# A change to a kernel

A Trainium2 kernel in raw Bass. Each change is traced through the code before it is run; then its result is given, and at the end why.

## The reference

~~~python
import math
import jax
import jax.numpy as jnp
from jax import lax
import numpy as np
D_MODEL = 1024
BATCH = 1
SEQ = 512
DEPTH = 1
HEAD_DIM = 64
N_HEADS_SB = 8
N_HEADS_DIL = 8
D_SB = N_HEADS_SB * HEAD_DIM
D_DIL = N_HEADS_DIL * HEAD_DIM
D_MIX = D_SB + D_DIL
D_FF = 2816
DIL_CONFIGS = ((128, 1), (512, 4), (2048, 16))
BLOCK = 128
N_BUCKETS = 32
MAX_DISTANCE = 2048
N_MOD = 9
EPS = 1e-6
NEG_INF = -1e30
kernel_name = 'hybrid_stickbreak_dilated_macaron_adaln'
def rmsnorm(x, g):
    x32 = x.astype(jnp.float32)
    y = x32 * lax.rsqrt(jnp.mean(x32 * x32, axis=-1, keepdims=True) + EPS)
    return y.astype(x.dtype) * g
def modulate(x, g, shift, scale):
    return rmsnorm(x, g) * (1 + scale[:, None, :]) + shift[:, None, :]
def swiglu(h, w_gate, w_up, w_down):
    return (jax.nn.silu(h @ w_gate) * (h @ w_up)) @ w_down
def to_heads(a, n_heads):
    b, s, _ = a.shape
    return a.reshape(b, s, n_heads, HEAD_DIM).transpose(0, 2, 1, 3)
def from_heads(a):
    b, h, s, d = a.shape
    return a.transpose(0, 2, 1, 3).reshape(b, s, h * d)
def t5_causal_bucket(n):
    max_exact = N_BUCKETS // 2
    nf = np.maximum(n, 1).astype(np.float32)
    large = max_exact + (np.log(nf / max_exact) / math.log(MAX_DISTANCE / max_exact)
                         * (N_BUCKETS - max_exact)).astype(np.int32)
    large = np.minimum(large, N_BUCKETS - 1)
    return np.where(n < max_exact, n, large).astype(np.int32)
def stick_breaking_attention(q, k, v):
    b, h, s, dh = q.shape
    n_blk = s // BLOCK
    scale = dh ** -0.5
    key_pos = jnp.arange(s)
    def one_block(blk):
        qb = lax.dynamic_slice_in_dim(q, blk * BLOCK, BLOCK, axis=2)
        z = jnp.einsum('bhtd,bhsd->bhts', qb, k).astype(jnp.float32) * scale
        q_pos = blk * BLOCK + jnp.arange(BLOCK)
        causal = key_pos[None, :] < q_pos[:, None]
        log_not = jnp.where(causal, jax.nn.log_sigmoid(-z), 0.0)
        suffix = lax.cumsum(log_not, axis=3, reverse=True) - log_not
        w = jnp.where(causal, jnp.exp(jax.nn.log_sigmoid(z) + suffix), 0.0)
        return jnp.einsum('bhts,bhsd->bhtd', w.astype(v.dtype), v)
    out = lax.map(one_block, jnp.arange(n_blk))
    return out.transpose(1, 2, 0, 3, 4).reshape(b, h, s, dh)
def dilated_config(q, k, v, bias_table, window, dilation):
    b, h, s, dh = q.shape
    n_steps = window // dilation
    sub_len = s // dilation
    n_blk = -(-sub_len // BLOCK)
    pad = n_blk * BLOCK - sub_len
    def to_residue(a):
        a = a.reshape(b, h, sub_len, dilation, dh).transpose(0, 1, 3, 2, 4)
        a = jnp.pad(a, ((0, 0), (0, 0), (0, 0), (0, pad), (0, 0)))
        return a.reshape(b, h, dilation, n_blk, BLOCK, dh)
    def with_prev(a):
        prev = jnp.pad(a, ((0, 0), (0, 0), (0, 0), (1, 0), (0, 0), (0, 0)))[:, :, :, :-1]
        return jnp.concatenate([prev, a], axis=4)
    qr = to_residue(q)
    kb = with_prev(to_residue(k))
    vb = with_prev(to_residue(v))
    z = jnp.einsum('bhrnqd,bhrnkd->bhrnqk', qr, kb).astype(jnp.float32) * (dh ** -0.5)
    step = BLOCK + np.arange(BLOCK)[:, None] - np.arange(2 * BLOCK)[None, :]
    in_band = (step >= 0) & (step <= n_steps)
    has_prev = (np.arange(n_blk)[:, None, None] > 0) | (np.arange(2 * BLOCK)[None, None, :] >= BLOCK)
    valid = in_band[None] & has_prev
    bias = bias_table[t5_causal_bucket(np.arange(n_steps + 1) * dilation)]
    bias = bias[np.clip(step, 0, n_steps)].astype(jnp.float32)
    z = z + bias.transpose(2, 0, 1)[None, :, None, None]
    z = jnp.where(valid[None, None, None], z, NEG_INF)
    m = jnp.max(z, axis=-1, keepdims=True)
    e = jnp.exp(z - m)
    denom = jnp.sum(e, axis=-1)
    o = jnp.einsum('bhrnqk,bhrnkd->bhrnqd', e.astype(v.dtype), vb) / denom[..., None].astype(v.dtype)
    lse = m[..., 0] + jnp.log(denom)
    def from_residue(a):
        a = a.reshape(b, h, dilation, n_blk * BLOCK, a.shape[-1])[:, :, :, :sub_len]
        return a.transpose(0, 1, 3, 2, 4).reshape(b, h, s, a.shape[-1])
    return from_residue(o), from_residue(lse[..., None])[..., 0]
def dilated_attention(q, k, v, bias_table):
    outs, lses = [], []
    for window, dilation in DIL_CONFIGS:
        o, lse = dilated_config(q, k, v, bias_table, window, dilation)
        outs.append(o)
        lses.append(lse)
    alpha = jax.nn.softmax(jnp.stack(lses, axis=0), axis=0)
    return jnp.einsum('cbhs,cbhsd->bhsd', alpha.astype(q.dtype), jnp.stack(outs, axis=0))
def token_mixer(h, w_in, g_sb_out, g_dil_out, w_out, rel_bias):
    qkv = h @ w_in
    q_sb, k_sb, v_sb, q_dil, k_dil, v_dil = jnp.split(
        qkv, [D_SB, 2 * D_SB, 3 * D_SB, 3 * D_SB + D_DIL, 3 * D_SB + 2 * D_DIL], axis=-1)
    o_sb = stick_breaking_attention(to_heads(q_sb, N_HEADS_SB), to_heads(k_sb, N_HEADS_SB),
                                    to_heads(v_sb, N_HEADS_SB))
    o_dil = dilated_attention(to_heads(q_dil, N_HEADS_DIL), to_heads(k_dil, N_HEADS_DIL),
                              to_heads(v_dil, N_HEADS_DIL), rel_bias)
    o_sb = rmsnorm(o_sb, g_sb_out[:, None, :])
    o_dil = rmsnorm(o_dil, g_dil_out[:, None, :])
    o = jnp.concatenate([from_heads(o_sb), from_heads(o_dil)], axis=-1)
    return o @ w_out
def setup_inputs(seed: int = 0) -> dict:
    key = jax.random.key(seed)
    ks = jax.random.split(key, 20)
    f32 = jnp.float32
    def nrm(k, shape, scale):
        return jax.random.normal(k, shape, f32) * scale
    def gain(k, shape):
        return 1.0 + 0.05 * jax.random.normal(k, shape, f32)
    L, D = DEPTH, D_MODEL
    return {
        'x': nrm(ks[0], (BATCH, SEQ, D), 1.0),
        'c': nrm(ks[1], (BATCH, D), 1.0),
        'w_ada': nrm(ks[2], (L, D, N_MOD * D), 0.5 * D ** -0.5),
        'b_ada': nrm(ks[3], (L, N_MOD * D), 0.02),
        'g_ffn1': gain(ks[4], (L, D)),
        'w1_gate': nrm(ks[5], (L, D, D_FF), D ** -0.5),
        'w1_up': nrm(ks[6], (L, D, D_FF), D ** -0.5),
        'w1_down': nrm(ks[7], (L, D_FF, D), D_FF ** -0.5),
        'g_mix': gain(ks[8], (L, D)),
        'w_in': nrm(ks[9], (L, D, 3 * D_MIX), D ** -0.5),
        'g_sb_out': gain(ks[10], (L, N_HEADS_SB, HEAD_DIM)),
        'g_dil_out': gain(ks[11], (L, N_HEADS_DIL, HEAD_DIM)),
        'w_out': nrm(ks[12], (L, D_MIX, D), D_MIX ** -0.5),
        'rel_bias': nrm(ks[13], (N_BUCKETS, N_HEADS_DIL), 0.5),
        'g_ffn2': gain(ks[14], (L, D)),
        'w2_gate': nrm(ks[15], (L, D, D_FF), D ** -0.5),
        'w2_up': nrm(ks[16], (L, D, D_FF), D ** -0.5),
        'w2_down': nrm(ks[17], (L, D_FF, D), D_FF ** -0.5),
        'g_final': gain(ks[18], (D,)),
    }
def reference(x, c, w_ada, b_ada, g_ffn1, w1_gate, w1_up, w1_down, g_mix, w_in, g_sb_out,
              g_dil_out, w_out, rel_bias, g_ffn2, w2_gate, w2_up, w2_down, g_final):
    for l in range(DEPTH):
        mod = (jax.nn.silu(c) @ w_ada[l] + b_ada[l]).reshape(c.shape[0], N_MOD, D_MODEL)
        sh1, sc1, gt1, sh2, sc2, gt2, sh3, sc3, gt3 = [mod[:, i] for i in range(N_MOD)]
        h = modulate(x, g_ffn1[l], sh1, sc1)
        x = x + 0.5 * gt1[:, None, :] * swiglu(h, w1_gate[l], w1_up[l], w1_down[l])
        h = modulate(x, g_mix[l], sh2, sc2)
        x = x + gt2[:, None, :] * token_mixer(h, w_in[l], g_sb_out[l], g_dil_out[l], w_out[l], rel_bias)
        h = modulate(x, g_ffn2[l], sh3, sc3)
        x = x + 0.5 * gt3[:, None, :] * swiglu(h, w2_gate[l], w2_up[l], w2_down[l])
    return rmsnorm(x, g_final)
_drawn_inputs = setup_inputs
def setup_inputs(seed=0):
    import zlib
    import numpy as np
    out = dict(_drawn_inputs(seed))
    spreads = {}
    factors = {'g_ffn1': 7.683, 'g_mix': 3.881, 'g_sb_out': 26.643, 'g_dil_out': 26.973, 'g_ffn2': 7.951}
    for name, (base, spread) in spreads.items():
        noise = np.random.default_rng([zlib.crc32(name.encode()), seed]).standard_normal(out[name].shape)
        drawn = base * np.exp(spread * noise) if base else spread * noise
        out[name] = jnp.asarray(drawn.astype(out[name].dtype))
    for name, factor in factors.items():
        out[name] = (out[name] * factor).astype(out[name].dtype)
    return out
~~~

## The kernel

This version passes the check below. Parts that the changes do not touch are left out, as marked.

~~~python
import numpy as np
import concourse.bass as bass
from concourse import mybir
from contextlib import ExitStack
SEQ, D, D_FF, DH = 512, 1024, 2816, 64
P = 128
KC = D // P
FC = D_FF // P
NB = SEQ // P
PAIRS = 8
N_SB = 4
D_GRP = 512
EPS = 1e-6
NEG = -1e30
PACK = sum(SEQ - P * j for j in range(NB))
ROW = 640
ADA_FIRST, ADA_COLS = 8, 256
ADA_BLOCKS = 9 * D // ADA_COLS
ARENA = 2 * FC * SEQ
SLOT = 2048
def build(nc, x, c, w_ada, b_ada, g_ffn1, w1_gate, w1_up, w1_down, g_mix, w_in, g_sb_out, g_dil_out, w_out,
          rel_bias, g_ffn2, w2_gate, w2_up, w2_down, g_final, masks, onehot, bias_rows, bias_copies, out):
    f32, f32r, i32 = mybir.dt.float32, mybir.dt.float32r, mybir.dt.int32
    ALU = mybir.AluOpType
    ACT = mybir.ActivationFunctionType
    ds = bass.ds
    ctx = ExitStack()
    with ctx:
        def sb(name, shape, dt=f32):
            return ctx.enter_context(nc.sbuf_tensor(name, shape, dt))
        def sem(name):
            return ctx.enter_context(nc.semaphore(name))
        xT = sb("xT", [P, KC * SEQ])
        hh = sb("hh", [P, KC, SEQ], f32r)
        hl = sb("hl", [P, KC, SEQ], f32r)
        w_raw = sb("w_raw", [P, 2 * SLOT])
        w_hi = sb("w_hi", [P, 2 * SLOT], f32r)
        w_lo = sb("w_lo", [P, 2 * SLOT], f32r)
        ada = sb("ada", [P, 8, ADA_COLS])
        ada_acc = sb("ada_acc", [P, 2, ADA_COLS])
        sumsq = sb("sumsq", [P, NB])
        tmp = sb("tmp", [P, 5, SEQ])
        ident = sb("ident", [P, P])
        ones = sb("ones", [P, P])
        vecs = sb("vecs", [P, 120])
# ... lines 46 to 49 left out
        eps = sb("eps", [P, 2])
# ... lines 51 to 55 left out
        at = [0]
        def place(name, shape, dt=f32):
            size = 4 * int(np.prod(shape[1:]))
            assert at[0] + size <= 4 * ARENA
            at[0] += size
            return nc.alloc_sbuf_tensor_at(name, shape, dt, offset=arena_at + at[0] - size)
# ... lines 62 to 68 left out
        at[0] = 0
        guh = place("guh", [P, FC * SEQ], f32r)
        gul = place("gul", [P, FC * SEQ], f32r)
        at[0] = 0
# ... lines 73 to 79 left out
        E = [place("E0", [P, PACK]), place("E1", [P, PACK])]
        mh = [place("mh0", [P, PACK], f32r), place("mh1", [P, PACK], f32r)]
        ml = [place("ml0", [P, PACK], f32r), place("ml1", [P, PACK], f32r)]
        maskm = place("maskm", [P, 5, P])
        maskr = place("maskr", [P, 4, P], f32r)
        halves = maskm[:, 4, :]
        at[0] = 0
        o_nat = place("o_nat", [P, NB, D])
        sil = [tmp[:, 0, :], tmp[:, 1, :]]
        gut = [tmp[:, 2, :], tmp[:, 3, :]]
        ssum = tmp[:, 4, :]
        adaf = ada[:, :, :].rearrange("p t n -> p (t n)")
        tbl = [adaf[:, SEQ * n:SEQ * n + SEQ] for n in range(2)]
        ident_r, ntri, nones, negm = (maskr[:, n, :] for n in range(4))
        ps = ctx.enter_context(nc.psum_tensor("ps", [P, 8, SEQ], f32))
        def bank(n):
            return ps[:, n, :]
        B_Y, B_MOD, B_ST = (4, 5), 6, 7
        B_MOD0 = (4, 5, 6)
        B_Z, B_O, B_P = (0, 3), 6, 7
        B_OUT = (7, 0, 1, 2, 4, 5, 3, 6)
        def two(ap, b0):
            return [(ap[:, 0:512], bank(b0)),
                    (ap[:, 512:1280].rearrange("p (b n) -> p b n", b=2), ps[:, b0 + 1:b0 + 3, 0:384])]
        OFF = [0, 512, 896, 1152]
        PB = [(0, 0), (1, 0), (2, 0), (2, 256)]
        WID = [SEQ - P * j for j in range(NB)]
# ... lines 107 to 122 left out
        s_sq, s_ssum, s_stat, s_ln, s_rstd = (sem(n) for n in ("s_sq", "s_ssum", "s_stat", "s_ln", "s_rstd"))
        s_t, s_hh, s_hl = (sem(n) for n in ("s_t", "s_hh", "s_hl"))
        s_gate, s_sil, s_up, s_gu, s_guh, s_gul = (sem(n) for n in ("s_gate", "s_sil", "s_up", "s_gu", "s_guh", "s_gul"))
        s_half, s_y, s_xn = sem("s_half"), sem("s_y"), sem("s_xn")
# ... lines 127 to 131 left out
        s_tbl = [sem("s_tbl0"), sem("s_tbl1")]
        s_zt, s_nm, s_ex, s_rd, s_pn = (sem(n) for n in ("s_zt", "s_nm", "s_ex", "s_rd", "s_pn"))
        s_osq, s_ost, s_oln, s_ors, s_ot, s_oh, s_ol = (
            sem(n) for n in ("s_osq", "s_ost", "s_oln", "s_ors", "s_ot", "s_oh", "s_ol"))
        s_copies, s_ident = sem("s_copies"), sem("s_ident")
        s_fy, s_ft, s_fo, s_out = sem("s_fy"), sem("s_ft"), sem("s_fo"), sem("s_out")
        N_FFN1, N_DOWN1, N_OUT, N_FFN2, N_DOWN2 = 0, 11, 19, 21, 32
        GB, DB = FC // 2, KC
        ADA_LOOP = ADA_BLOCKS - ADA_FIRST
        ADA_DOWN = ADA_LOOP - 2 * GB
        H0 = 2 * N_SB
        Y_OUT, Y_FFN2 = KC, 2 * KC
        def X(ch):
            return xT[:, SEQ * ch:SEQ * ch + SEQ]
        def part(t, n):
            return t[:, OFF[n]:OFF[n] + WID[n]]
        block = ctx.enter_context(nc.Block())
        @block.sync
        def _(sp):
            wv = w_ada[0].rearrange("(t p) n -> p t n", p=P)
            def load_first(b):
                for m in range(2):
                    sp.dma_start(ada0[b][:, :, m, :], wv[:, :, m * D + P * b:m * D + P * b + P]).then_inc(s_ada0[b], 16)
            def load_ada(n):
                for e, free in enumerate((s_adah, s_adap)):
                    sp.wait_ge(free, n + 1)
                    sp.dma_start(ada[:, 4 * e:4 * e + 4, :], wv[:, 4 * e:4 * e + 4, ds((n + ADA_FIRST) * ADA_COLS, ADA_COLS)]
                                 ).then_inc(s_adal[e], 16)
            def load(name, n, src):
                s = slots[name]
                sp.wait_ge(s["split"], n + 1)
                t, cols = src.shape[1], src.shape[2]
                dst = s["raw"][:, 0:t * cols].rearrange("p (t n) -> p t n", t=t)
                sp.dma_start(dst, src).then_inc(s["loaded"], 16)
            def load_ffn(f, wg, wu, wd, n0, n1):
                g = wg[0].rearrange("(t p) n -> p t n", p=P)
                u = wu[0].rearrange("(t p) n -> p t n", p=P)
                d = wd[0].rearrange("(t p) n -> p t n", p=P)
                if f == 0:
                    sp.wait_ge(s_masks, 16)
                    sp.dma_start(x_nat[:], x[0].rearrange("(b p) d -> p b d", p=P)).then_inc(s_x, 16)
                    load_first(0)
                    load("A", n0, g[:, :, 0:256])
                    load_first(1)
                    load("B", n0, u[:, :, 0:256])
                    for b in range(2, ADA_FIRST):
                        load_first(b)
                    sp.wait_ge(s_browc, 2)
                    sp.dma_start(bias_rows, brow[0:8, :]).then_inc(s_browd, 16)
                    load_ada(0)
                    load_ada(1)
                with sp.Fori(1 - f, GB) as i:
                    load("A", n0 + i, g[:, :, ds(i * 256, 256)])
                    if f == 0:
                        load_ada(2 * i)
                    load("B", n0 + i, u[:, :, ds(i * 256, 256)])
                    if f == 0:
                        load_ada(2 * i + 1)
                with sp.Fori(0, ADA_DOWN) as m:
                    load("A", n1 + m, d[:, 0:11, ds(m * P, P)])
                    load("B", n1 + m, d[:, 11:22, ds(m * P, P)])
                    if f == 0:
                        load_ada(m + 2 * GB)
                for m in range(ADA_DOWN, DB):
                    load("A", n1 + m, d[:, 0:11, m * P:m * P + P])
                    load("B", n1 + m, d[:, 11:22, m * P:m * P + P])
# ... lines 198 to 206 left out
            def load_table(h):
                src = bass.AP(tensor=bias_copies.tensor, offset=(h - H0) * P * ROW + P - 1, ap=[[ROW - 1, P], [1, SEQ]])
                sp.dma_start(tbl[h % 2], src).then_inc(s_tbl[h % 2], 16)
            sp.wait_ge(s_copies, 16)
            sp.wait_ge(s_adap, ADA_LOOP + 1)
            load_table(H0)
            load_table(H0 + 1)
            for p in range(N_SB, PAIRS):
# ... lines 215 to 217 left out
                if p > N_SB:
                    for h in (2 * p, 2 * p + 1):
                        sp.wait_ge(s_nm, h - H0 - 1)
                        load_table(h)
            for name in "qkv":
                sp.wait_ge(slots[name]["split"], PAIRS + 1)
            wo = w_out[0].rearrange("(t p) n -> p t n", p=P)
            with sp.Fori(0, 2) as i:
                load("A", N_OUT + i, wo[:, :, ds(i * 512, 256)])
                load("B", N_OUT + i, wo[:, :, ds(i * 512 + 256, 256)])
            load_ffn(1, w2_gate, w2_up, w2_down, N_FFN2, N_DOWN2)
            ov = out[0].rearrange("(b p) d -> p b d", p=P)
            for n in range(4):
                sp.wait_ge(s_fo, 2 * n + 2)
                sp.dma_start(ov[:, :, 256 * n:256 * n + 256], o_nat[:, :, 256 * n:256 * n + 256]).then_inc(s_out, 16)
            sp.wait_ge(s_out, 64)
        ADA_POOL, ADA_DVE = (0, 1, 3, 5), (2, 4, 6, 7)
        @block.gpsimd
        def _(pool):
            pool.sem_inc(s_adah, 1)
            pool.sem_inc(s_adap, 1)
            nc.gpsimd.memset(rel[:], 1.0).then_inc(s_rel1, 1)
            nc.gpsimd.memset(ones[:], 1.0).then_inc(s_ones, 1)
            nc.gpsimd.memset(eps[:, 0:1], EPS).then_inc(s_eps, 1)
            nc.gpsimd.memset(eps[:, 1:2], 1.0).then_inc(s_eps, 1)
            tt = nc.gpsimd.tensor_tensor
            def times_c(a, t, n):
                return tt(a, a, csil[:, t:t + n].unsqueeze(2).broadcast_to([P, n, ADA_COLS]), ALU.mult)
            pool.wait_ge(s_csil, 1)
            for n, b in enumerate(ADA_POOL):
                pool.wait_ge(s_ada0[b], 32)
                a = ada0[b][:, :, :, :].rearrange("p t m n -> p t (m n)")
                times_c(a, 0, KC).then_inc(s_adax, 1)
                pool.wait_ge(s_adax, 2 * n + 1)
                tt(a[:, 0:4, :], a[:, 0:4, :], a[:, 4:8, :], ALU.add).then_inc(s_adax, 1)
                pool.wait_ge(s_adax, 2 * n + 2)
                tt(a[:, 0:2, :], a[:, 0:2, :], a[:, 2:4, :], ALU.add).then_inc(s_sump, 1)
            with pool.Fori(0, ADA_LOOP // 2) as i:
                for r in range(2):
                    n = 2 * i + r
                    acc = ada_acc[:, r, :]
                    for e in range(2):
                        a = ada[:, 4 * e:4 * e + 4, :]
                        pool.wait_ge(s_adal[e], 16 * n + 16)
                        times_c(a, 4 * e, 4).then_inc(s_adac, 1)
                        pool.wait_ge(s_adac, 5 * n + 2 * e + 1)
                        tt(a[:, 0:2, :], a[:, 0:2, :], a[:, 2:4, :], ALU.add).then_inc(s_adac, 1)
                        pool.wait_ge(s_adac, 5 * n + 2 * e + 2)
                        if e == 0:
                            pool.wait_ge(s_adam, n + 1)
                            tt(acc, a[:, 0, :], a[:, 1, :], ALU.add).then_inc(s_adah, 1)
                    tt(a[:, 0, :], a[:, 0, :], a[:, 1, :], ALU.add).then_inc(s_adac, 1)
                    pool.wait_ge(s_adac, 5 * n + 5)
                    pool.wait_ge(s_adah, n + 2)
                    tt(acc, acc, a[:, 0, :], ALU.add).then_inc(s_adap, 1)
            def lo(name, p):
                s = slots[name]
                pool.wait_ge(s["his"], p + 1)
                tt(s["lo"], s["raw"], s["hi"].bitcast(f32), ALU.subtract).then_inc(s["split"], 1)
            for name in "qkv":
                lo(name, 0)
            pool.wait_ge(s_stat, 1)
            nc.gpsimd.memset(vph[:].bitcast(f32), 0.0).then_inc(s_vz, 1)
            nc.gpsimd.memset(vpl[:].bitcast(f32), 0.0).then_inc(s_vz, 1)
            with pool.Fori(1, PAIRS) as p:
                for name in "qkv":
                    lo(name, p)
            lo("B", N_FFN2)
        @block.scalar
        def _(act):
            fn = nc.scalar.activation
            def hi(name, n):
                s = slots[name]
                act.wait_ge(s["loaded"], 16 * n + 16)
                fn(s["hi"], s["raw"], ACT.Copy).then_inc(s["his"], 1)
            parts = [(b_ada[0].rearrange("(r n) -> r n", n=P), 0, 72), (c[0].rearrange("(r n) -> r n", n=P), 72, 8),
                     (g_ffn1[0].rearrange("(r n) -> r n", n=P), 80, 8), (g_mix[0].rearrange("(r n) -> r n", n=P), 88, 8),
# ... lines 295 to 297 left out
            for src, o, n in parts:
                act.dma_start(rows[o:o + n, :], src).then_inc(s_vec, 16)
            act.dma_start(maskf[:], masks[0]).then_inc(s_masks, 16)
            act.dma_start(oneh[0:33, :], onehot).then_inc(s_oneh, 16)
            act.wait_ge(s_rel1, 1)
            act.dma_start(rel[0:32, :], rel_bias).then_inc(s_oneh, 16)
            act.sem_inc(s_sil, 2)
            act.sem_inc(s_oln, 1)
            act.wait_ge(s_masks, 16)
            fn(ident[:], maskf[:], ACT.Copy).then_inc(s_ident, 1)
            act.wait_ge(s_eps, 2)
            act.wait_ge(s_vecs, 1)
            fn(csil[:], vecs[:, 72:80], ACT.Silu).then_inc(s_csil, 1)
            def rstd(k):
                if k == 0:
                    act.wait_ge(s_bcast, NB)
                else:
                    act.wait_ge(s_stat, k)
                fn(ssum, bank(B_ST), ACT.Ln, bias=eps[:, 0:1], scale=1.0 / D).then_inc(s_ln, 1)
                act.wait_ge(s_ln, k + 1)
                fn(ssum, ssum, ACT.Exp, scale=-0.5).then_inc(s_rstd, 1)
            act.wait_ge(s_x, 16)
            for b in range(NB):
# ... lines 321 to 323 left out
                fn(tmp[:, e:e + 2, :].rearrange("p a n -> p (a n)"), x_nat[:, b, :], ACT.Square,
                   accum_out=sumsq[:, b:b + 1]).then_inc(s_sumsq, 1)
            nc.scalar.preload_act_table_set("natural_log_exp_and_others")
            rstd(0)
            for ch in range(0, KC, 2):
                act.wait_ge(s_xt, ch + 1)
                fn(X(ch), bank(0), ACT.Copy).then_inc(s_xev[0], 1)
            def ada_product(n):
                b = ADA_DVE[n]
                act.wait_ge(s_ada0[b], 32)
                for t in range(KC):
                    last = fn(ada0[b][:, t, :, :], ada0[b][:, t, :, :], ACT.Copy, scale=csil[:, t:t + 1])
                last.then_inc(s_adav, 1)
            def modulated(k):
                if k > 0:
                    rstd(k)
                for ch in range(KC):
                    act.wait_ge(s_t, KC * k + ch + 1)
                    fn(hh[:, ch, :], tmp[:, ch % 4, :], ACT.Identity, bias=mod[:, 24 * k + ch:24 * k + ch + 1]).then_inc(s_hh, 1)
                    if k == 0 and ch == 0:
                        hi("B", N_FFN1)
                    if k == 0 and ch in (0, 1, 3, 4):
                        ada_product((ch + 1) // 2 if ch < 4 else 3)
            def square(k, ch, buf):
                act.wait_ge(s_xn, KC * (k - 1) + ch + 3)
                act.wait_ge(s_ssum, KC * (k - 1) + ch + 1)
                fn(gut[buf], xT[:, ds(ch * SEQ, SEQ)], ACT.Square).then_inc(s_sq, 1)
            def ffn(f, n0, n1):
                if f > 0:
                    hi("B", n0)
                modulated(2 * f)
                nc.scalar.preload_act_table_set("silu_and_others")
                with act.Fori(0, GB) as i:
                    j0 = 2 * i + FC * f
                    for r in range(2):
                        act.wait_ge(s_gate, j0 + r + 1)
                        if r == 1:
                            hi("A", n0 + i + 1)
                        act.wait_ge(s_gu, j0 + r + 1)
                        fn(sil[r], bank(r), ACT.Silu).then_inc(s_sil, 1)
                    for r in range(2):
                        act.wait_ge(s_gu, j0 + r + 3)
                        fn(guh[:, ds(i * 1024 + SEQ * r, SEQ)], gut[r], ACT.Copy).then_inc(s_guh, 1)
                    hi("B", n0 + i + 1)
                def down(m, r, last):
                    act.wait_ge(s_half, KC * f + m + 1)
                    if not last:
                        hi("A", n1 + m + 1)
                    else:
                        if f == 0:
                            hi("q", 0)
                            hi("k", 0)
                        nc.scalar.preload_act_table_set("natural_log_exp_and_others")
                    square(2 * f + 1, m, r)
                    if not last:
                        hi("B", n1 + m + 1)
                with act.Fori(0, 3) as i:
                    for r in range(2):
                        down(2 * i + r, r, False)
                down(6, 0, False)
                down(7, 1, True)
            hi("A", N_FFN1)
            ffn(0, N_FFN1, N_DOWN1)
            def evac_q(p):
                act.wait_ge(s_pq, p + 1)
                fn(qh[:], bank(B_P), ACT.Copy, scale=DH ** -0.5).then_inc(s_qh, 1)
            def evac_k(p):
                act.wait_ge(s_pk, p + 1)
                fn(kh[:], bank(B_O), ACT.Copy).then_inc(s_kh, 1)
            def evac_v(p, b=B_P):
                act.wait_ge(s_pv, p + 1)
                fn(vsb[:], bank(b), ACT.Copy).then_inc(s_vsb, 1)
            def evac_values(p):
                act.wait_ge(s_vt, p + 1)
                fn(vph[:, :, 0:3:2, :], by_token, ACT.Copy).then_inc(s_vh, 1)
            def stick_softplus(h, r):
                act.wait_ge(s_abs, h + 1)
                fn(E[r][:], E[r][:], ACT.Exp, scale=-1.0).then_inc(s_e, 1)
                act.wait_ge(s_e, h + 1)
                fn(E[r][:], E[r][:], ACT.Ln, bias=eps[:, 1:2]).then_inc(s_l, 1)
            def softplus_hi(h, r):
                act.wait_ge(s_sp, h + 1)
                fn(mh[r][:], E[r][:], ACT.Copy).then_inc(s_sph, 1)
# ... lines 407 to 413 left out
            def dil_exp(h, r):
                act.wait_ge(s_nm, h - H0 + 1)
                for n in range(NB):
                    last = fn(part(E[r], n), part(E[r], n), ACT.Exp, bias=stats[:, r, 1, n:n + 1],
                              accum_out=stats[:, r, 2, n:n + 1])
                last.then_inc(s_ex, 1)
            def dil_weights(h, r):
                act.wait_ge(s_tr, h + 1)
                for o, z in two(mh[r], B_Z[r]):
                    last = fn(o, z, ACT.Copy)
                last.then_inc(s_wh, 1)
            def out_square(p):
                act.wait_ge(s_avh, 2 * p + 2)
                fn(gut[0], bank(B_O), ACT.Square).then_inc(s_osq, 1)
            def out_rstd(p, b=B_P):
                act.wait_ge(s_ost, p + 1)
                fn(sil[1], bank(b), ACT.Ln, bias=eps[:, 0:1], scale=1.0 / DH).then_inc(s_oln, 1)
                act.wait_ge(s_oln, p + 2)
                fn(sil[1], sil[1], ACT.Exp, scale=-0.5).then_inc(s_ors, 1)
            def out_hi(p):
                act.wait_ge(s_ot, p + 2)
                fn(oTh[:, ds(p * SEQ, SEQ)], sil[0], ACT.Copy).then_inc(s_oh, 1)
# ... lines 436 to 491 left out
            for ch in range(KC):
                if ch in (1, 3, 5):
                    act.wait_ge(s_y, Y_OUT + ch + 1)
                    hi("ABA"[ch // 2], (N_OUT + 1, N_OUT + 1, N_FFN2)[ch // 2])
                square(2, ch, ch % 2)
            ffn(1, N_FFN2, N_DOWN2)
            rstd(3)
            for ch in range(KC):
                act.wait_ge(s_ft, ch + 1)
                fn(o_nat[:, :, P * ch:P * ch + P], bank(ch % 2).rearrange("p (b n) -> p b n", b=NB),
                   ACT.Copy).then_inc(s_fo, 1)
        @block.vector
        def _(dve):
            tt, stt = nc.vector.tensor_tensor, nc.vector.scalar_tensor_tensor
            def lo(name, n):
                s = slots[name]
                dve.wait_ge(s["his"], n + 1)
                tt(s["lo"], s["raw"], s["hi"].bitcast(f32), ALU.subtract).then_inc(s["split"], 1)
# ... lines 510 to 516 left out
            dve.wait_ge(s_vect, 1)
            nc.vector.tensor_copy(vecs[:], ps[:, 4, 0:120]).then_inc(s_vecs, 1)
            for b in range(NB):
                dve.wait_ge(s_sumsq, b + 1)
# ... lines 521 to 529 left out
            def add_squares(k, ch, buf):
                dve.wait_ge(s_sq, KC * (k - 1) + ch + 1)
                dve.wait_ge(s_ssum, KC * (k - 1) + ch + 1)
                tt(ssum, ssum, gut[buf], ALU.add).then_inc(s_ssum, 1)
            def ada_first(n):
                dve.wait_ge(s_adav, n + 1)
                a = ada0[ADA_DVE[n]][:, :, :, :].rearrange("p t m n -> p t (m n)")
                tt(a[:, 0:4, :], a[:, 0:4, :], a[:, 4:8, :], ALU.add).then_inc(s_sumv, 1)
                dve.wait_ge(s_sumv, 2 * n + 1)
                tt(a[:, 0:2, :], a[:, 0:2, :], a[:, 2:4, :], ALU.add).then_inc(s_sumv, 1)
            def mod_first(ch):
                dve.wait_ge(s_mod0, ch + 1)
                tt(mod[:, ch:ch + KC + 1:KC], ps[:, B_MOD0[ch % 3], 0:2], vecs[:, ch:ch + KC + 1:KC], ALU.add).then_inc(s_modv0, 1)
                dve.wait_ge(s_modv0, ch + 1)
                stt(amp[:, ch:ch + 1], mod[:, KC + ch:KC + ch + 1], 1.0, vecs[:, 80 + ch:81 + ch], ALU.add, ALU.mult).then_inc(s_amp0, 1)
                dve.wait_ge(s_amp0, ch + 1)
            def ada_vec(n, col):
                dve.wait_ge(s_adam, n + 3)
                o = 2 * ADA_FIRST + 2 * n
                tt(mod[:, ds(o, 2)], ps[:, B_MOD, col:col + 2], vecs[:, ds(o, 2)], ALU.add).then_inc(s_modv, 1)
            def amplitude(k, count):
                stt(amp[:, KC * k:KC * k + KC], mod[:, 24 * k + 8:24 * k + 16], 1.0, vecs[:, 80 + 8 * k:88 + 8 * k],
                    ALU.add, ALU.mult).then_inc(s_amp, 1)
                dve.wait_ge(s_amp, count)
            def gate_of(k, factor, count):
                nc.vector.tensor_scalar(hgate[:, KC * k:KC * k + KC], mod[:, 24 * k + 16:24 * k + 24], factor, None,
                                        ALU.mult).then_inc(s_amp, 1)
                dve.wait_ge(s_amp, count)
            def modulated(k):
                dve.wait_ge(s_rstd, k + 1)
                def h_lo(ch):
                    dve.wait_ge(s_hh, KC * k + ch + 1)
                    stt(hl[:, ch, :], tmp[:, ch % 4, :], mod[:, 24 * k + ch:24 * k + ch + 1], hh[:, ch, :].bitcast(f32),
                        ALU.add, ALU.subtract).then_inc(s_hl, 1)
# ... lines 564 to 585 left out
            def residual(y, ch, b, buf, k, g, last):
                dve.wait_ge(s_y, y + 1)
                xs = xT[:, ds(ch * SEQ, SEQ)]
                stt(xs, bank(b), hgate[:, ds(ch + KC * g, 1)], xs, ALU.mult, ALU.add).then_inc(s_xn, 1)
                if not last:
                    add_squares(k, ch, buf)
            def ffn(f, n0, n1):
                modulated(2 * f)
                dve.wait_ge(s_browd, 16)
                with dve.Fori(0, GB) as i:
                    j0 = 2 * i + FC * f
                    if f == 0:
                        ada_vec(2 * i, 0)
                    lo("A", n0 + i + 1)
                    for r in range(2):
                        dve.wait_ge(s_sil, j0 + r + 3)
                        dve.wait_ge(s_up, j0 + r + 1)
                        tt(gut[r], sil[r], bank(2 + r), ALU.mult).then_inc(s_gu, 1)
                        dve.wait_ge(s_guh, j0 + r + 1)
                        o = i * 1024 + SEQ * r
                        tt(gul[:, ds(o, SEQ)], gut[r], guh[:, ds(o, SEQ)].bitcast(f32), ALU.subtract).then_inc(s_gul, 1)
                    lo("B", n0 + i + 1)
                    if f == 0:
                        ada_vec(2 * i + 1, 2)
                if f == 0:
                    dve.wait_ge(s_modv, 2 * GB + 1)
                    gate_of(0, 0.5, 1)
                def down(m, r, last):
                    if not last:
                        lo("A", n1 + m + 1)
                    residual(Y_FFN2 * f + m, m, B_Y[r], r, 2 * f + 1, 2 * f, last)
                    if not last:
                        lo("B", n1 + m + 1)
                with dve.Fori(0, 3) as i:
                    for r in range(2):
                        down(2 * i + r, r, False)
                        if f == 0:
                            ada_vec(2 * i + r + 2 * GB, 4 * r)
                down(6, 0, False)
                down(7, 1, True)
            ffn(0, N_FFN1, N_DOWN1)
            def q_lo(p):
                dve.wait_ge(s_qh, p + 1)
                stt(ql[:], bank(B_P), DH ** -0.5, qh[:].bitcast(f32), ALU.mult, ALU.subtract).then_inc(s_qr, 1)
            def k_lo(p):
                dve.wait_ge(s_kh, p + 1)
                tt(kl[:], bank(B_O), kh[:].bitcast(f32), ALU.subtract).then_inc(s_kr, 1)
            def v_lo(p):
                dve.wait_ge(s_vh, p + 1)
                tt(vpl[:, :, 0:3:2, :], by_token, vph[:, :, 0:3:2, :].bitcast(f32), ALU.subtract).then_inc(s_vr, 1)
            def stick_abs(h, r):
                dve.wait_ge(s_s, h + 1)
                for e, z in two(E[r], B_Z[r]):
                    last = nc.vector.tensor_scalar(e.bitcast(i32), z.bitcast(i32), 0x7FFFFFFF, None, ALU.bitwise_and)
                last.then_inc(s_abs, 1)
            def stick_softplus(h, r):
                dve.wait_ge(s_l, h + 1)
                for e, z in two(E[r], B_Z[r]):
                    last = stt(e, z, 0.0, e, ALU.max, ALU.add)
                last.then_inc(s_sp, 1)
            def softplus_lo(h, r):
                dve.wait_ge(s_sph, h + 1)
                tt(ml[r][:], E[r][:], mh[r][:].bitcast(f32), ALU.subtract).then_inc(s_spl, 1)
            def stick_lo(h, r):
                dve.wait_ge(s_wh, h + 1)
                tt(ml[r][:], E[r][:], mh[r][:].bitcast(f32), ALU.subtract).then_inc(s_wlo, 1)
# ... lines 652 to 670 left out
            def dil_lo(h, r):
                dve.wait_ge(s_wh, h + 1)
                for (l, z), (w, _) in zip(two(ml[r], B_Z[r]), two(mh[r], B_Z[r])):
                    last = tt(l, z, w.bitcast(f32), ALU.subtract)
                last.then_inc(s_wlo, 1)
            def out_norm(p):
                dve.wait_ge(s_ors, p + 1)
                stt(sil[0], bank(B_O), vecs[:, ds(p + 112, 1)], sil[1], ALU.mult, ALU.mult).then_inc(s_ot, 1)
            def out_lo(p):
                dve.wait_ge(s_oh, p + 1)
                o = ds(p * SEQ, SEQ)
                tt(oTl[:, o], sil[0], oTh[:, o].bitcast(f32), ALU.subtract).then_inc(s_ol, 1)
# ... lines 683 to 725 left out
            out_lo(PAIRS - 1)
            for ch in range(KC):
                residual(Y_OUT + ch, ch, B_OUT[ch], ch % 2, 2, 1, ch == KC - 1)
                if ch in (0, 2, 4):
                    lo("ABA"[ch // 2], (N_OUT + 1, N_OUT + 1, N_FFN2)[ch // 2])
            ffn(1, N_FFN2, N_DOWN2)
            dve.wait_ge(s_rstd, 4)
            for ch in range(KC):
                if ch >= 2:
                    dve.wait_ge(s_ft, ch - 1)
                stt(sil[ch % 2], X(ch), vecs[:, 104 + ch:105 + ch], ssum, ALU.mult, ALU.mult).then_inc(s_fy, 1)
        @block.tensor
        def _(pe):
            mm = nc.tensor.matmul
            def product(dst, w_h, w_l, a_h, a_l, start, stop):
                mm(dst, w_h, a_h, start=start, stop=False, skip_group_check=True)
                mm(dst, w_h, a_l, start=False, stop=False, skip_group_check=True)
                return mm(dst, w_l, a_h, start=False, stop=stop, skip_group_check=True)
            def tile(name, t, cols, col):
                s = slots[name]
                o = t * cols + col
                return s["hi"][:, o:o + P], s["lo"][:, o:o + P]
            pe.sem_inc(s_adam, 2)
            pe.wait_ge(s_vec, 128)
            pe.wait_ge(s_ident, 1)
            nc.tensor.transpose(ps[:, 4, 0:120], rows[0:120, :], ident[0:120, 0:120]).then_inc(s_vect, 1)
            pe.wait_ge(s_ones, 1)
            for b in range(NB):
                pe.wait_ge(s_diag, b + 1)
                mm(ps[:, B_ST, P * b:P * b + P], ones[:], diag[:, b % 2, :], start=True, stop=True).then_inc(s_bcast, 1)
            pe.wait_ge(s_x, 16)
            for ch in range(KC):
# ... lines 758 to 763 left out
            mm(ps[0:8, 2, :], rel[0:33, 0:8], oneh[0:33, 0:512], start=True, stop=True)
            mm(ps[0:8, 3, 0:128], rel[0:33, 0:8], oneh[0:33, 512:640], start=True, stop=True).then_inc(s_brow, 1)
            def stat(k):
                pe.wait_ge(s_ssum, KC * k)
                mm(bank(B_ST), ones[:], ssum, start=True, stop=False, skip_group_check=True)
                pe.wait_ge(s_sq, KC * k)
                mm(bank(B_ST), ones[:], gut[1], start=False, stop=True, skip_group_check=True).then_inc(s_stat, 1)
            def modulation_first(ch):
                if ch in ADA_POOL:
# ... lines 773 to 782 left out
            def ada_block(n, r, col):
                pe.wait_ge(s_adap, n + 2)
                pe.wait_ge(s_modv, n + 1)
                for e in range(2):
                    last = mm(ps[:, B_MOD, col + e:col + e + 1], ada_acc[:, r, P * e:P * e + P], ones[:, 0:1],
                              start=True, stop=True)
                last.then_inc(s_adam, 1)
            def ffn(f, n0, n1):
                early = range(4 - 2 * f)
                def first_product(b, k):
                    w_h, w_l = tile("AB"[b // 2], k, 256, P * (b % 2))
                    last = product(bank(b), w_h, w_l, hh[:, k, :], hl[:, k, :], k == 0, k == KC - 1)
                    if k == KC - 1:
                        last.then_inc(s_gate if b < 2 else s_up, 1)
                if f == 0:
                    modulation_first(0)
# ... lines 799 to 832 left out
                def down(m, r):
                    pe.wait_ge(s_xn, m + Y_FFN2 * f + 1)
                    for n, name in enumerate("AB"):
                        pe.wait_ge(slots[name]["split"], n1 + m + 2)
                        pe.wait_ge(s_gul, FC * f + 11 * n + 11)
                        for k in range(11):
                            w_h, w_l = tile(name, k, P, 0)
                            o = SEQ * (11 * n + k)
                            last = product(bank(B_Y[r]), w_h, w_l, guh[:, o:o + SEQ], gul[:, o:o + SEQ],
                                           n == 0 and k == 0, n == 1 and k == 10)
                        if n == 0:
                            last.then_inc(s_half, 1)
                    last.then_inc(s_y, 1)
                with pe.Fori(0, ADA_DOWN // 2) as i:
                    for r in range(2):
                        down(2 * i + r, r)
                        if f == 0:
                            ada_block(2 * i + r + 2 * GB, r, 4 * r)
                down(6, 0)
                down(7, 1)
                stat(2 * f + 1)
            ffn(0, N_FFN1, N_DOWN1)
            def project(name, p, b, free, count, done):
                pe.wait_ge(slots[name]["split"], p + 2)
                pe.wait_ge(free, count)
                for k in range(KC):
                    w_h, w_l = tile(name, k, P, 0)
                    last = product(bank(b), w_h, w_l, hh[:, k, :], hl[:, k, :], k == 0, k == KC - 1)
                last.then_inc(done, 1)
            def values_by_token(p):
                pe.wait_ge(s_vsb, p + 1)
                for b in range(NB):
                    last = nc.tensor.transpose(ps[:, B_P, P * b:P * b + P], vsb[:, P * b:P * b + P], ident[:])
                last.then_inc(s_vt, 1)
# ... lines 867 to 910 left out
            def scores(p, r, dil):
                pe.wait_ge(s_qr, p + 1)
                pe.wait_ge(s_kr, p + 1)
                pe.wait_ge(s_wlo, 2 * p + r + 1)
                (dil_scores if dil else stick_scores)(2 * p + r, r)
            def out_stat(p, b=B_P):
                pe.wait_ge(s_osq, p + 1)
                mm(bank(b), halves, gut[0], start=True, stop=True).then_inc(s_ost, 1)
# ... lines 919 to 954 left out
            def out_part(ch, pairs):
                name = "AABB"[ch % 4]
                pe.wait_ge(slots[name]["split"], N_OUT + ch // 4 + 2)
                for k in pairs:
                    pe.wait_ge(s_ol, k + 1)
                    w_h, w_l = tile(name, k, 256, P * (ch % 2))
                    o = SEQ * k
                    last = product(bank(B_OUT[ch]), w_h, w_l, oTh[:, o:o + SEQ], oTl[:, o:o + SEQ], k == 0, k == PAIRS - 1)
                if k == PAIRS - 1:
                    last.then_inc(s_y, 1)
# ... lines 965 to 983 left out
                out_part(ch, range(7, 8))
            out_part(3, range(2, 8))
            for ch in range(4, KC):
                out_part(ch, range(8))
            stat(2)
            ffn(1, N_FFN2, N_DOWN2)
            for ch in range(KC):
                pe.wait_ge(s_fy, ch + 1)
                if ch >= 2:
                    pe.wait_ge(s_fo, ch - 1)
                for b in range(NB):
                    last = nc.tensor.transpose(ps[:, ch % 2, P * b:P * b + P], sil[ch % 2][:, P * b:P * b + P], ident[:])
                last.then_inc(s_ft, 1)
_INS = ["x", "c", "w_ada", "b_ada", "g_ffn1", "w1_gate", "w1_up", "w1_down", "g_mix", "w_in", "g_sb_out", "g_dil_out",
        "w_out", "rel_bias", "g_ffn2", "w2_gate", "w2_up", "w2_down", "g_final"]
def _shape_constants():
    import math
    k, q = np.arange(P)[:, None], np.arange(P)[None, :]
    masks = np.stack([
        (k == q).astype(np.float32),
        -(k >= q).astype(np.float32),
        -np.ones((P, P), np.float32),
        np.where(k < q, 0, NEG).astype(np.float32),
        (k // DH == q // DH).astype(np.float32),
    ])
    n = SEQ - 1 - np.arange(ROW)
    near = np.maximum(n, 0)
    large = 16 + (np.log(np.maximum(near, 1).astype(np.float32) / 16) / math.log(2048 / 16) * 16).astype(np.int32)
    bucket = np.where(near < 16, near, np.minimum(large, 31))
    times = (n <= 128).astype(int) + (n % 4 == 0) + (n % 16 == 0)
    times = np.where(n >= 0, times, 0)
    onehot = np.zeros((33, ROW), np.float32)
    onehot[bucket, np.arange(ROW)] = 1
    onehot[32] = np.where(times > 0, np.log(np.maximum(times, 1)), NEG)
    return masks, onehot
def kernel(**inputs):
# ... lines 1020 to 1026 left out
    for name, a in feeds:
        arrays[f"in_{name}"] = a
        args.append(nc.dram_tensor(f"in_{name}", a.shape, f32, kind="ExternalInput").ap())
    args.append(nc.dram_tensor("bias_rows", (8, ROW), f32, kind="Internal").ap())
    args.append(nc.dram_tensor("bias_copies", (8, P, ROW), f32, kind="Internal").ap())
    args.append(nc.dram_tensor("out_0", (1, SEQ, D), f32, kind="ExternalOutput").ap())
# ... lines 1033 to 1036 left out
~~~

## The check

Each version is built for the chip and then run in the instruction-level simulator with its race detector on. The run must end, and the outputs must be finite and agree with the reference within bounds. A version can fail by a data race, a semaphore race, a deadlock, NaN or inf, wrong values, a read of memory that it has not written, or a refusal by the build. The simulator fills memory that was never written with NaN and refuses most reads of bytes that still belong to an earlier tile. The race detector takes semaphore waits and drains, with what follows from them, as order. Queue order serves between TensorE's matmuls and transposes, except in the row-tile case below; on another engine it does not order a compute instruction's write after an earlier compute instruction's read, whatever the distance. It also counts as data races, when nothing orders them, two engines on one PSUM bank and 32-partition quadrant, reads included; two matmuls from different row tiles of one tiling mode into one bank and quadrant; and two Pool instructions in which different Q7 cores both read or both write the same 16 partitions, the cores being counted from each operand's start partition. A wait on an engine's compute instruction covers its earlier compute instructions. Most reads of SBUF or PSUM bytes last written under another tensor's name are refused, padding included.

## Change 1, to the kernel above

~~~diff
--- before.py
+++ after.py
@@ -31,8 +31,11 @@
         def sem(name):
             return ctx.enter_context(nc.semaphore(name))
         xT = sb("xT", [P, KC * SEQ])
-        hh = sb("hh", [P, KC, SEQ], f32r)
-        hl = sb("hl", [P, KC, SEQ], f32r)
+        input_at = (nc.sbuf_base + 31) // 32 * 32
+        sb("input_region", [P, 2 * KC * SEQ + 8])
+        hh = nc.alloc_sbuf_tensor_at("hh", [P, KC, SEQ], f32r, offset=input_at)
+        hl = nc.alloc_sbuf_tensor_at("hl", [P, KC, SEQ], f32r, offset=input_at + 4 * KC * SEQ)
+        o_nat = nc.alloc_sbuf_tensor_at("o_nat", [P, NB, D], f32, offset=input_at)
         w_raw = sb("w_raw", [P, 2 * SLOT])
         w_hi = sb("w_hi", [P, 2 * SLOT], f32r)
         w_lo = sb("w_lo", [P, 2 * SLOT], f32r)
@@ -83,8 +86,6 @@
         maskm = place("maskm", [P, 5, P])
         maskr = place("maskr", [P, 4, P], f32r)
         halves = maskm[:, 4, :]
-        at[0] = 0
-        o_nat = place("o_nat", [P, NB, D])
         sil = [tmp[:, 0, :], tmp[:, 1, :]]
         gut = [tmp[:, 2, :], tmp[:, 3, :]]
         ssum = tmp[:, 4, :]
@@ -135,6 +136,7 @@
             sem(n) for n in ("s_osq", "s_ost", "s_oln", "s_ors", "s_ot", "s_oh", "s_ol"))
         s_copies, s_ident = sem("s_copies"), sem("s_ident")
         s_fy, s_ft, s_fo, s_out = sem("s_fy"), sem("s_ft"), sem("s_fo"), sem("s_out")
+        s_fl, s_fr, s_fs = sem("s_fl"), sem("s_fr"), [sem("s_fs0"), sem("s_fs1")]
         N_FFN1, N_DOWN1, N_OUT, N_FFN2, N_DOWN2 = 0, 11, 19, 21, 32
         GB, DB = FC // 2, KC
         ADA_LOOP = ADA_BLOCKS - ADA_FIRST
@@ -227,9 +229,11 @@
                 load("B", N_OUT + i, wo[:, :, ds(i * 512 + 256, 256)])
             load_ffn(1, w2_gate, w2_up, w2_down, N_FFN2, N_DOWN2)
             ov = out[0].rearrange("(b p) d -> p b d", p=P)
-            for n in range(4):
-                sp.wait_ge(s_fo, 2 * n + 2)
-                sp.dma_start(ov[:, :, 256 * n:256 * n + 256], o_nat[:, :, 256 * n:256 * n + 256]).then_inc(s_out, 16)
+            for n in range(2):
+                for e in range(2):
+                    b = 2 * e + n
+                    sp.wait_ge(s_fs[e], n + 1)
+                    sp.dma_start(ov[:, b, :], o_nat[:, b, :]).then_inc(s_out, 16)
             sp.wait_ge(s_out, 64)
         ADA_POOL, ADA_DVE = (0, 1, 3, 5), (2, 4, 6, 7)
         @block.gpsimd
@@ -302,6 +306,7 @@
             act.wait_ge(s_rel1, 1)
             act.dma_start(rel[0:32, :], rel_bias).then_inc(s_oneh, 16)
             act.sem_inc(s_sil, 2)
+            act.sem_inc(s_fo, 2)
             act.sem_inc(s_oln, 1)
             act.wait_ge(s_masks, 16)
             fn(ident[:], maskf[:], ACT.Copy).then_inc(s_ident, 1)
@@ -348,6 +353,9 @@
                 act.wait_ge(s_xn, KC * (k - 1) + ch + 3)
                 act.wait_ge(s_ssum, KC * (k - 1) + ch + 1)
                 fn(gut[buf], xT[:, ds(ch * SEQ, SEQ)], ACT.Square).then_inc(s_sq, 1)
+            def by_token_out(ch, b):
+                act.wait_ge(s_ft, ch + 3)
+                fn(o_nat[:, :, ds(P * ch, P)], bank(b).rearrange("p (b n) -> p b n", b=NB), ACT.Copy).then_inc(s_fo, 1)
             def ffn(f, n0, n1):
                 if f > 0:
                     hi("B", n0)
@@ -374,13 +382,15 @@
                             hi("q", 0)
                             hi("k", 0)
                         nc.scalar.preload_act_table_set("natural_log_exp_and_others")
+                    if f == 1 and (m != 0 if isinstance(m, int) else True):
+                        by_token_out(m - 1, 1 - r)
                     square(2 * f + 1, m, r)
                     if not last:
                         hi("B", n1 + m + 1)
+                down(0, 0, False)
                 with act.Fori(0, 3) as i:
                     for r in range(2):
-                        down(2 * i + r, r, False)
-                down(6, 0, False)
+                        down(2 * i + 1 + r, 1 - r, False)
                 down(7, 1, True)
             hi("A", N_FFN1)
             ffn(0, N_FFN1, N_DOWN1)
@@ -495,11 +505,15 @@
                     hi("ABA"[ch // 2], (N_OUT + 1, N_OUT + 1, N_FFN2)[ch // 2])
                 square(2, ch, ch % 2)
             ffn(1, N_FFN2, N_DOWN2)
-            rstd(3)
-            for ch in range(KC):
-                act.wait_ge(s_ft, ch + 1)
-                fn(o_nat[:, :, P * ch:P * ch + P], bank(ch % 2).rearrange("p (b n) -> p b n", b=NB),
-                   ACT.Copy).then_inc(s_fo, 1)
+            act.wait_ge(s_stat, 3)
+            fn(sumsq[:], ps[:, B_ST, 0:NB], ACT.Ln, bias=eps[:, 0:1], scale=1.0 / D).then_inc(s_fl, 1)
+            act.wait_ge(s_fl, 1)
+            fn(sumsq[:], sumsq[:], ACT.Exp, scale=-0.5).then_inc(s_fr, 1)
+            act.wait_ge(s_fr, 1)
+            by_token_out(KC - 1, 1)
+            act.wait_ge(s_fo, KC + 2)
+            for b in range(2):
+                fn(o_nat[:, b, :], o_nat[:, b, :], ACT.Copy, scale=sumsq[:, b:b + 1]).then_inc(s_fs[0], 1)
         @block.vector
         def _(dve):
             tt, stt = nc.vector.tensor_tensor, nc.vector.scalar_tensor_tensor
@@ -614,14 +628,19 @@
                     if not last:
                         lo("A", n1 + m + 1)
                     residual(Y_FFN2 * f + m, m, B_Y[r], r, 2 * f + 1, 2 * f, last)
+                    if f == 1:
+                        dve.wait_ge(s_xn, Y_FFN2 + m + 3)
+                        dve.wait_ge(s_ft, m + 1)
+                        nc.vector.tensor_scalar(sil[r], xT[:, ds(m * SEQ, SEQ)], vecs[:, ds(m + 104, 1)], None,
+                                                ALU.mult).then_inc(s_fy, 1)
                     if not last:
                         lo("B", n1 + m + 1)
-                with dve.Fori(0, 3) as i:
+                down(0, 0, False)
+                with dve.Fori(0, ADA_DOWN // 2) as i:
                     for r in range(2):
-                        down(2 * i + r, r, False)
+                        down(2 * i + 1 + r, 1 - r, False)
                         if f == 0:
                             ada_vec(2 * i + r + 2 * GB, 4 * r)
-                down(6, 0, False)
                 down(7, 1, True)
             ffn(0, N_FFN1, N_DOWN1)
             def q_lo(p):
@@ -729,11 +748,10 @@
                 if ch in (0, 2, 4):
                     lo("ABA"[ch // 2], (N_OUT + 1, N_OUT + 1, N_FFN2)[ch // 2])
             ffn(1, N_FFN2, N_DOWN2)
-            dve.wait_ge(s_rstd, 4)
-            for ch in range(KC):
-                if ch >= 2:
-                    dve.wait_ge(s_ft, ch - 1)
-                stt(sil[ch % 2], X(ch), vecs[:, 104 + ch:105 + ch], ssum, ALU.mult, ALU.mult).then_inc(s_fy, 1)
+            dve.wait_ge(s_fr, 1)
+            dve.wait_ge(s_fo, KC + 2)
+            for b in range(2, NB):
+                nc.vector.tensor_scalar(o_nat[:, b, :], o_nat[:, b, :], sumsq[:, b:b + 1], None, ALU.mult).then_inc(s_fs[1], 1)
         @block.tensor
         def _(pe):
             mm = nc.tensor.matmul
@@ -745,6 +763,7 @@
                 s = slots[name]
                 o = t * cols + col
                 return s["hi"][:, o:o + P], s["lo"][:, o:o + P]
+            pe.sem_inc(s_ft, 2)
             pe.sem_inc(s_adam, 2)
             pe.wait_ge(s_vec, 128)
             pe.wait_ge(s_ident, 1)
@@ -787,6 +806,12 @@
                     last = mm(ps[:, B_MOD, col + e:col + e + 1], ada_acc[:, r, P * e:P * e + P], ones[:, 0:1],
                               start=True, stop=True)
                 last.then_inc(s_adam, 1)
+            def by_token_out(ch, r):
+                pe.wait_ge(s_fy, ch + 1)
+                pe.wait_ge(s_fo, ch + 1)
+                for b in range(NB):
+                    last = nc.tensor.transpose(ps[:, r, P * b:P * b + P], sil[r][:, P * b:P * b + P], ident[:])
+                last.then_inc(s_ft, 1)
             def ffn(f, n0, n1):
                 early = range(4 - 2 * f)
                 def first_product(b, k):
@@ -842,16 +867,18 @@
                                            n == 0 and k == 0, n == 1 and k == 10)
                         if n == 0:
                             last.then_inc(s_half, 1)
+                            if f == 1 and (m != 0 if isinstance(m, int) else True):
+                                by_token_out(m - 1, 1 - r)
                     last.then_inc(s_y, 1)
+                down(0, 0)
                 with pe.Fori(0, ADA_DOWN // 2) as i:
                     for r in range(2):
-                        down(2 * i + r, r)
+                        down(2 * i + 1 + r, 1 - r)
                         if f == 0:
                             ada_block(2 * i + r + 2 * GB, r, 4 * r)
-                down(6, 0)
                 down(7, 1)
-                stat(2 * f + 1)
             ffn(0, N_FFN1, N_DOWN1)
+            stat(1)
             def project(name, p, b, free, count, done):
                 pe.wait_ge(slots[name]["split"], p + 2)
                 pe.wait_ge(free, count)
@@ -987,13 +1014,16 @@
                 out_part(ch, range(8))
             stat(2)
             ffn(1, N_FFN2, N_DOWN2)
-            for ch in range(KC):
-                pe.wait_ge(s_fy, ch + 1)
-                if ch >= 2:
-                    pe.wait_ge(s_fo, ch - 1)
+            for src in (ssum, gut[1]):
+                if src is ssum:
+                    pe.wait_ge(s_ssum, 3 * KC)
+                else:
+                    pe.wait_ge(s_sq, 3 * KC)
                 for b in range(NB):
-                    last = nc.tensor.transpose(ps[:, ch % 2, P * b:P * b + P], sil[ch % 2][:, P * b:P * b + P], ident[:])
-                last.then_inc(s_ft, 1)
+                    last = mm(ps[:, B_ST, b:b + 1], src[:, P * b:P * b + P], ones[:, 0:1], start=src is ssum,
+                              stop=src is not ssum, skip_group_check=True)
+            last.then_inc(s_stat, 1)
+            by_token_out(KC - 1, 1)
 _INS = ["x", "c", "w_ada", "b_ada", "g_ffn1", "w1_gate", "w1_up", "w1_down", "g_mix", "w_in", "g_sb_out", "g_dil_out",
         "w_out", "rel_bias", "g_ffn2", "w2_gate", "w2_up", "w2_down", "g_final"]
 def _shape_constants():
~~~

### Trace

1. Hunks in order.
 - Allocation: `hh` and `hl` move into `input_region`, and `o_nat` is placed at the same offset as `hh`.
 - The arena copy of `o_nat` is removed.
 - New semaphores: `s_fl`, `s_fr`, `s_fs[0..1]`.
 - SP: the output leaves per token block instead of per column group.
 - ACT: `s_fo` is seeded with 2. `by_token_out` is added inside `down`, the down loop is re-phased to 0 | 1..6 | 7, and the tail computes rstd into `sumsq`, then scales blocks 0 and 1.
 - DVE: `sil[r] = xT * g_final` is added in `down` for f=1, with the same re-phasing. The tail scales blocks 2 and 3.
 - PE: `s_ft` is seeded with 2. Transposes go inside `down` into banks 0/1, `stat(1)` moves after `ffn(0)`, and a new final statistic of eight N=1 matmuls goes into bank 7 columns 0..3.

2. Region sizes. `hh` is 8·512·4 = 16384 bytes per partition, and `hl` is the same. The region is 2·8·512+8 floats = 32800 bytes, so 32 bytes cover the rounding of `input_at`. `o_nat` is 4·1024·4 = 16384 bytes and lies exactly over `hh`. Growth is small.

3. Is `hh` still being read when `o_nat` is first written? The first write is ACT `by_token_out(0, 0)` in down(1), behind `act.wait_ge(s_ft, ch + 3)` = 3. That value comes from the PE transposes of channel 0, issued after all gate/up matmuls of `ffn(1)`. Matmuls complete in program order, and a wait on a PE instruction covers earlier ones. The DVE reads of `hh` in `h_lo` precede those matmuls. The eight column writes fill all of `o_nat` under its own name before the scaling reads it.

4. Buffer parity. down(0,0), then `down(2 * i + 1 + r, 1 - r)`: i=0 gives (1,1),(2,0); i=1 gives (3,1),(4,0); i=2 gives (5,1),(6,0); then (7,1). The buffer is m%2 throughout. `by_token_out(m - 1, 1 - r)` at m=1 uses bank 0 and `sil[0]`; at m=4, bank 1 and `sil[1]`; at m=7, bank 0. The tail call is (7, 1). These agree with what DVE wrote. The loop variable is not an `int`, so the guard is True inside Fori.

5. `sil` reuse. DVE waits `s_ft >= m + 1`, and the seed is 2, so m=2 needs 3: channel 0's transposes have finished reading `sil[0]`. Channel 7 needs 8, which is channel 5 done. Before m=0, the DVE reads of `sil` in the gate loop are ordered through `s_gu`, ACT's `s_guh`, and DVE's wait on `s_guh`. The `xT` read waits `s_xn >= Y_FFN2 + m + 3`, the threshold that `square(3, m, ...)` uses for the same residual.

6. Banks 0/1. PE waits `s_fo >= ch + 1`; channel 2 needs 3, ACT's evacuation of channel 0. Channel 0 needs only the seed, but `s_fy >= 1` follows the gate-phase products of DVE, which followed the Silu reads of banks 0 and 1. Banks 2 and 3 are not touched. ACT reads one of the two while PE fills the other.

7. Can the down pipeline lock? In down(m), PE finishes the A half, raises `s_half`, then waits `s_fy >= m`.
 - DVE's fy(m-1) needs `s_y` of m-1 (already issued by PE) and `s_sq` of m-1, from ACT's down(m-1).
 - ACT's down(m-1) evacuates channel m-2, whose transpose PE issued in down(m-1).
 - DVE's `lo("B", n1 + m)` follows fy(m-1), while PE asks for that B only after the transposes.
 - DVE's lo A for m+1 needs ACT's hi A after `s_half` of m, already raised before PE blocks.
 - Last trip: `s_ft` reaches 10, ACT's wait for channel 7 is 10, and `s_fo` reaches 10 = KC+2. There is no cycle.

8. Ada work for f=0, now after down(1..6). ADA_DOWN = 28-22 = 6. SP's `load_ada(25)` after the m=3 weights waits `s_adah >= 26`, i.e. Pool's n=24, which waits `s_adam >= 25`, i.e. `ada_block(22)`, after PE down(1). That needs only the m=1 weights. `load_ada(27)` at m=5 needs Pool n=26 and `ada_block(24)`, after PE down(3) and DVE's `ada_vec(23)` after down(2); the m=3 weights are loaded by then. The columns 4·r match on PE and DVE.

9. `stat(1)` after `ffn(0)` sits at the same point of the PE stream. `s_stat` counts 1, 2, then 3 from the tail, which ACT awaits. The `rstd(3)` block carried waits on `s_stat`, `s_ln` and `s_rstd`; `s_fl` and `s_fr` replace them for `sumsq`. Nothing printed still waits for `s_rstd` at 4.

10. Output side. SP pairs e=0 with blocks 0,1 on `s_fs[0]`, and e=1 with blocks 2,3 on `s_fs[1]`. ACT scales `range(2)` in that order and DVE scales `range(2, NB)`. Four DMAs give `s_out` 64. Scaling waits for `s_fo` 10 on both engines and for `s_fr`. `ACT.Copy` with a per-partition scale is legal and already used in `ada_product`.

11. The final statistic, written out:
 `for src in (ssum, gut[1]):` ... `mm(ps[:, B_ST, b:b + 1], src[...], ones[:, 0:1], start=src is ssum, stop=src is not ssum, skip_group_check=True)`.
 The waits are right: `s_ssum >= 24` covers channels 0..6, and `s_sq >= 24` covers channel 7 in `gut[1]`. Operands are [128 x 128] and [128 x 1] with output [128 x 1], all fp32. The product puts token sums on partitions, as `sumsq[:, b:b+1]` needs.

12. Do the four groups survive each other? The issue order is start b=0, start b=1, start b=2, start b=3, then accumulate b=0..3. All are in bank 7 across all four quadrants. The Trainium skill's PSUM page states that a matmul with `first_mm` clears the written-bits (not data) of the whole 2 KiB bank on the quadrants it writes, and that a later matmul without it overwrites where the bit is clear.
 - After b=0: the bit of column 0 is set.
 - After b=1: column 0 clear, column 1 set.
 - After b=3: only column 3 is set; columns 0, 1 and 2 hold their ssum totals with clear bits.
 - Second pass, b=0, start=False: the bit is clear, so column 0 is overwritten with channel 7's sum alone. The same happens to columns 1 and 2.
 - b=3: the bit is set, so it accumulates correctly.
 `skip_group_check=True` switches off the check on such groups, and the page says no error is raised.

13. Size of the effect. Tokens 0..383 get a mean square from 128 of 1024 features, divided by D, roughly one eighth of the true value. exp(-0.5·ln) is then about 2.8 times too large, and finite. Blocks 0 and 1 (scaled by ACT) and 2 (by DVE) leave wrong; block 3 is right. The old `stat(3)` had one group per bank, so it never met this.

14. Left-out parts include the seeding of `s_xn` and `s_ssum` and parts of `ffn` and `modulated`; the finding rests on none of them. No race, semaphore fault or cycle was found ahead of it. The forecast is a completed run whose first three token blocks carry wrong finite values, because later starts in bank 7 cancel earlier groups. The remaining doubt is whether the simulator's clearing spans the whole bank.

Verdict before the run: it gives wrong values (chance of passing: 5 in 100).

### Result

The version gave wrong values.

~~~text
output 0 (1, 512, 1024): relative error 1.646e+00 (under 2e-2 is asked for); farthest at (0, 299, 225): -21.84785270690918 for -6.1770124435424805
~~~

## Trying a fix

Step 12 found this. Token 299 lies in block 2, whose column keeps only channel 7's squares: -21.85 against -6.18 is 3.54 times too large, near step 13's 2.8; 1.646 covers the whole output. Bank 7 needs one start, on its first matmul.

~~~diff
--- before.py
+++ after.py
@@ -1021,5 +1021,5 @@
                     pe.wait_ge(s_sq, 3 * KC)
                 for b in range(NB):
-                    last = mm(ps[:, B_ST, b:b + 1], src[:, P * b:P * b + P], ones[:, 0:1], start=src is ssum,
+                    last = mm(ps[:, B_ST, b:b + 1], src[:, P * b:P * b + P], ones[:, 0:1], start=src is ssum and b == 0,
                               stop=src is not ssum, skip_group_check=True)
             last.then_inc(s_stat, 1)
~~~

The b=0 matmul on `ssum` writes all four quadrants, so its start clears bank 7's bits. Columns 1 to 3 then overwrite old data and set their bits, and the `gut[1]` pass adds everywhere. Counts, waits and space are unchanged. The new dependence is on overwriting where a bit is clear, which the wrong values already showed. A second fault hidden behind the values is possible but unlikely. Chance of passing: 93 in 100.

The patched version passed the check.

The pass confirms that the extra starts were the fault of the reported values. The patch cures it: columns 1 to 3 still begin afresh, and no wait, overlap or part of the change is given up. The cause's "Bank 7 needs one start" is too strict: ending each column's group before the next start would also serve. The patched version was not run on a chip.

## Why change 1 failed

The rule is from the Trainium skill's PSUM page: of accumulation groups open at once in one bank and quadrant, only the first matmul issued there may have `first_mm`, and the groups need disjoint columns. A chip would be harmed too: the page gives the clearing as measured on trn2, with no error raised. The old `stat(k)` was protected by having a single group over the whole bank.

The trace in hindsight. The forecast was right, and by the true cause. Step 12 decided it by following the written-bits through all eight matmuls; step 13 gave the blocks that leave wrong. Its factor of about 2.8 is a typical value, and a single token can differ from it.

One small slip stands in step 9: `rstd` waits on `s_stat` and `s_ln` but only raises `s_rstd`; the wait on `s_rstd` was in the vector engine's old tail. It changes nothing in the verdict. The doubt in step 14, whether the simulator's clearing spans the whole bank, is settled as far as the case needs: changing only which matmuls start makes the patched version pass, so a start clears the other columns of this statistic too. Neither run tests the rest of the bank. That pass also supports the closings of steps 3 to 10 on buffer reuse, semaphore counts and the re-phased loop under the check. The seeds of `s_xn` and `s_ssum` are in left-out lines, as step 14 says.

To carry over. When a change interleaves several accumulation groups in one PSUM bank and quadrant, follow the written-bits matmul by matmul: only the first matmul issued there may carry `start=True`, and the groups need disjoint columns. `skip_group_check=True` is a reason to do this by hand.
